# A change to a kernel

A Trainium2 kernel in Tile. Each change is traced through the code before it is run; then its result is given, and at the end why.

## The inputs

From the reference program:

~~~python
D_MODEL = 2048
BATCH = 1
SEQ = 256
DEPTH = 1
HEAD_DIM = 128
N_ATTN_HEADS = 8
ATTN_WIDTH = N_ATTN_HEADS * HEAD_DIM
CONV_CHANNELS = D_MODEL - ATTN_WIDTH
CONV_GROUPS = 8
MIX_WIDTH = ATTN_WIDTH + CONV_CHANNELS
IN_COLS = 3 * ATTN_WIDTH + 2 * CONV_CHANNELS
MOBA_BLOCK = 256
MOBA_TOPK = 3
Q_CHUNK = 64
CONV_WIDTH = 31
D_FF = 4 * D_MODEL
RMS_EPS = 1e-6
LN_EPS = 1e-5
kernel_name = 'hybrid_moba_conformer_layer'
_drawn_inputs = setup_inputs
def setup_inputs(seed: int = 0) -> dict:
    key = jax.random.key(seed)
    ks = jax.random.split(key, 14)
    f32 = jnp.float32
    def nrm(k, shape, scale):
        return jax.random.normal(k, shape, f32) * scale
    def gain(k, shape):
        return 1.0 + 0.02 * jax.random.normal(k, shape, f32)
    return {
        'x': nrm(ks[0], (BATCH, SEQ, D_MODEL), 1.0),
        'g_mix_pre': gain(ks[1], (DEPTH, D_MODEL)),
        'w_in': nrm(ks[2], (DEPTH, D_MODEL, IN_COLS), D_MODEL ** -0.5),
        'b_glu': nrm(ks[3], (DEPTH, 2 * CONV_CHANNELS), 0.02),
        'w_dw': nrm(ks[4], (DEPTH, CONV_WIDTH, CONV_CHANNELS), CONV_WIDTH ** -0.5),
        'b_dw': nrm(ks[5], (DEPTH, CONV_CHANNELS), 0.02),
        'ln_conv_g': gain(ks[6], (DEPTH, CONV_CHANNELS)),
        'ln_conv_b': nrm(ks[7], (DEPTH, CONV_CHANNELS), 0.02),
        'w_out': nrm(ks[8], (DEPTH, MIX_WIDTH, D_MODEL), MIX_WIDTH ** -0.5),
        'g_mix_post': gain(ks[9], (DEPTH, D_MODEL)),
        'g_ffn_pre': gain(ks[10], (DEPTH, D_MODEL)),
        'w_ff1': nrm(ks[11], (DEPTH, D_MODEL, D_FF), D_MODEL ** -0.5),
        'w_ff2': nrm(ks[12], (DEPTH, D_FF, D_MODEL), D_FF ** -0.5),
        'g_ffn_post': gain(ks[13], (DEPTH, D_MODEL)),
    }
def setup_inputs(seed=0):
    import zlib
    import numpy as np
    out = dict(_drawn_inputs(seed))
    spreads = {}
    factors = {'g_mix_pre': 3.007,
     'b_glu': 3.7,
     'ln_conv_g': 12.554,
     'ln_conv_b': 13.633,
     'g_mix_post': 3.733,
     'g_ffn_pre': 13.565,
     'g_ffn_post': 17.232,
     'b_dw': 5.899}
    for name, (base, spread) in spreads.items():
        noise = np.random.default_rng([zlib.crc32(name.encode()), seed]).standard_normal(out[name].shape)
        drawn = base * np.exp(spread * noise) if base else spread * noise
        out[name] = __import__('jax').numpy.asarray(drawn.astype(out[name].dtype))
    for name, factor in factors.items():
        out[name] = (out[name] * factor).astype(out[name].dtype)
    return out
~~~

## The kernel

This version passes the check below. Lines that stand in the diff are not repeated here, as marked.

~~~python
from collections import deque
from contextlib import ExitStack
import concourse.bass as bass
import concourse.tile as tile
from concourse import mybir
from concourse.masks import make_identity
from concourse._compat import with_exitstack
F32 = mybir.dt.float32
F32R = mybir.dt.float32r
BF16 = mybir.dt.bfloat16
AF = mybir.ActivationFunctionType
ALU = mybir.AluOpType
AX = mybir.AxisListType
P = 128
S = 256
NT = S // P
D = 2048
KD = D // P
AW = 1024
NH = 8
HD = 128
CC = 1024
GC = CC // P
CW = 31
PAD = CW - 1
FF = 8192
G = 512
CH = 1024
RMS_EPS = 1e-6
LN_EPS = 1e-5
MASKED = -1e36
@with_exitstack
def tile_hybrid_layer(
# ... lines 34 to 57 stand in the diff
    stat = ctx.enter_context(tc.tile_pool(name="stat", bufs=2))
    pmain = ctx.enter_context(tc.tile_pool(name="pmain", bufs=2, space=bass.MemoryType.PSUM))
    paux = ctx.enter_context(tc.tile_pool(name="paux", bufs=4, space=bass.MemoryType.PSUM))
    def aux(name):
        return paux.tile([P, G], F32, tag="aux", name=name)
    def acc():
        return pmain.tile([P, 2, G], F32, tag="mm", name="mm")
    due = {}
    filler = deque()
    clock = [0]
    rate = [4]
    def later(n, fn, *args):
        due.setdefault(clock[0] + n, deque()).append((fn, args))
    def tick():
        clock[0] += 1
        for fn, args in due.pop(clock[0], ()):
            fn(*args)
# ... lines 75 to 87 stand in the diff
        eng = nc.vector
        if pool_lo[0] and clock[0] % pool_lo[0] == 0:
            eng = nc.gpsimd
        eng.tensor_sub(lo[:, :n], raw[:, :n], hi[:, :n].bitcast(F32))
        return view(hi), view(lo)
    def mm_rows(ps, a, ak, t, wh, wl, nk, first, last):
# ... lines 94 to 123 stand in the diff
                o = ps[:, b, :].rearrange("p (h s) -> p h s", h=2)
                cs = slice(b * P, (b + 1) * P)
                st, en = first and j == 0, last and j == nk - 1
                low = lambda: nc.tensor.matmul(o[:, 0, tok], wl[:, j, cs], a[:, ak + j, 0, tok],
                                               start=False, stop=False)
                if en:
                    low()
# ... lines 131 to 158 stand in the diff
        nc.scalar.activation(tb, ps[:, :, S:], AF.Copy)
        z = pool.tile([P, 2, S], F32, tag="z", name="z", bufs=2)
        nc.vector.tensor_add(z, ps[:, :, :S], tb)
        return z
    def over(a, n):
        return a[:, None, :].to_broadcast([P, n, S])
    def rsqrt_row(ss, prev4, name):
        v4 = stat.tile([P, 1], F32, name=f"v4_{name}")
        nc.vector.tensor_scalar(v4, ss, 4.0 / D, prev4, op0=ALU.mult, op1=ALU.add)
        y = stat.tile([P, 1], F32, name=f"y_{name}")
        nc.scalar.activation(y, ss, AF.Sqrt, scale=4.0 / D, bias=prev4)
        nc.vector.reciprocal(y, y)
        t = stat.tile([P, 1], F32, name=f"t_{name}")
        nc.vector.tensor_scalar(t, v4, y, y, op0=ALU.mult, op1=ALU.mult)
        yn = stat.tile([P, 1], F32, name=f"yn_{name}")
        nc.vector.tensor_scalar_mul(yn, y, -1.0)
        r = stat.tile([P, 1], F32, name=f"r_{name}")
        nc.vector.tensor_scalar(r, t, -3.0, yn, op0=ALU.add, op1=ALU.mult)
        return r
    def sums_before(cols, n, name):
        s = stat.tile([P, 1], F32, name=f"sb_{name}")
        nc.vector.reduce_sum(s, cols[:, :n], axis=AX.X)
        p4 = stat.tile([P, 1], F32, name=f"p4_{name}")
        nc.vector.tensor_scalar(p4, s, 4.0 / D, 4.0 * RMS_EPS, op0=ALU.mult, op1=ALU.add)
        return p4
    def square_sum(dst, src):
        junk = stat.tile([P, G], BF16, name="junk", bufs=1)
        nc.scalar.activation(junk[:, :src.shape[-1]], src, AF.Square, accum_out=dst)
    def token_rows(rs, dst):
        p = aux("prow")
# ... lines 189 to 291 stand in the diff
                filler.append(tap(g + b, k) if k else first(g + b))
    def gate_out(ps, g, sig):
        z = merged(ph1, ps)
        nc.gpsimd.tensor_mul(z, z, over(Rx, 2))
        for b in range(2):
            nc.scalar.activation(sig[:, b, :], z[:, b, :], AF.Sigmoid, bias=col("bglu", GC + g + b))
    def value_out(ps, g, sig):
        z = merged(ph1, ps)
        nc.gpsimd.tensor_mul(z, z, over(Rx, 2))
        for b in range(2):
            nc.vector.scalar_tensor_tensor(hpad[:, g + b, PAD:], z[:, b, :], col("bglu", g + b),
                                           sig[:, b, :], op0=ALU.add, op1=ALU.mult)
# ... lines 304 to 321 stand in the diff
        nc.gpsimd.tensor_mul(tt, z, over(R, 2))
        return tt
    def scores(pair, qT, kT, pT):
        sc = ph1.tile([P, 2, 3 * P], F32, tag="sc", name="sc", bufs=2)
        mx = stat.tile([P, 2, 2], F32, name="mx")
        sm = stat.tile([P, 2, 2], F32, name="sm")
        for h in range(2):
            p = aux("psc")
            nc.tensor.matmul(p[:, :P], qT[:, h, :P], kT[:, h, :P], start=True, stop=True)
            nc.tensor.matmul(p[:, P:3 * P], qT[:, h, P:], kT[:, h, :], start=True, stop=True)
            slope = 2.0 ** (-8.0 * (2 * pair + h + 1) / NH)
            nc.vector.scalar_tensor_tensor(sc[:, h, :], dist, slope, p[:, :3 * P],
                                           op0=ALU.mult, op1=ALU.add)
        nc.vector.reduce_max(mx[:, :, 0], sc[:, :, :P], axis=AX.X)
        nc.vector.reduce_max(mx[:, :, 1], sc[:, :, P:], axis=AX.X)
        nc.vector.tensor_scalar_mul(mx, mx, -1.0)
        parts = [(h, t, sc[:, h, :P] if t == 0 else sc[:, h, P:]) for h in range(2) for t in range(NT)]
        for h, t, s in parts:
            nc.scalar.activation(s, s, AF.Exp, bias=mx[:, h, t:t + 1], accum_out=sm[:, h, t:t + 1])
# ... lines 341 to 347 stand in the diff
            for j in range(3):
                nc.tensor.transpose(p[:, j * P:(j + 1) * P], sc[:, h, j * P:(j + 1) * P], ident)
            nc.scalar.activation(pT[:, h, :], p[:, :3 * P], AF.Copy)
    def split(dst, kb, n, src):
        hi = dst[:, kb:kb + n, 0, :]
        nc.scalar.activation(hi, src, AF.Copy)
        nc.vector.tensor_sub(dst[:, kb:kb + n, 1, :], src, hi.bitcast(F32))
    def values(half, pTs, v):
        for b in range(2):
            p = aux("pav").rearrange("p (j s) -> p j s", j=2)
            for j in range(2):
                h = 2 * b + j
                hs = slice(h * HD, (h + 1) * HD)
# ... lines 361 to 398 stand in the diff
        tn = lnt("tn")
        nc.vector.tensor_mul(tn, rs, rs)
        nc.vector.tensor_mul(tn, tn, v1)
        nc.vector.tensor_scalar(tn, tn, -0.5, 1.5, op0=ALU.mult, op1=ALU.add)
        nc.vector.tensor_mul(rs, rs, tn)
        nc.vector.tensor_mul(y, y, over(rs, GC))
        for g in range(GC):
            last = nc.scalar.activation(ysq[:, g, :], y[:, g, :], AF.Silu,
# ... lines 407 to 432 stand in the diff
            square_sum(ssq[t][:, c:c + 1], pc[:, t, :])
            nc.gpsimd.tensor_mul(pc[:, t, :], pc[:, t, :], gbc_mix[:, c * G:(c + 1) * G])
    part.append(mg)
    p4m = [None] * NT
# ... lines 437 to 457 stand in the diff
            square_sum(ss[:, c:c + 1], xs[:, t, c * G:(c + 1) * G])
        tot = stat.tile([P, 1], F32, name="toth")
# ... lines 460 to 472 stand in the diff
    KQ = QF // P
    ssf = [stat.tile([P, 4], F32, name=f"ssf{t}") for t in range(NT)]
    p4f = [None] * NT
    def relu_squared(ps, ua, kb):
        z = merged(ph2, ps)
        t = ph2.tile([P, 2, S], F32, name="rl", bufs=2)
        nc.vector.scalar_tensor_tensor(t, z, 0.0, over(Rf, 2), op0=ALU.max, op1=ALU.mult)
# ... lines 480 to 492 stand in the diff
    gbc_ffn = ph2.tile([P, D], F32, name="gbc_ffn")
    nc.gpsimd.dma_start(gbc_ffn, g_ffn_post.to_broadcast([P, D]))
# ... lines 495 to 501 stand in the diff
        for c in range(4):
            cs = slice(c * G, (c + 1) * G)
            nc.vector.scalar_tensor_tensor(fp[:, t, cs], fp[:, t, cs], r, xs[:, t, cs],
                                           op0=ALU.mult, op1=ALU.add)
            nc.sync.dma_start(out2[t * P:(t + 1) * P, cs], fp[:, t, cs])
    def before_out():
        for t in range(NT):
            p4f[t] = sums_before(ssf[t], 3, f"f{t}")
    for q in range(NQ):
# ... lines 511 to 528 stand in the diff
            nc.vector.tensor_add(fc, ps, fc)
            if end:
                for t in range(NT):
# ... lines 532 to 541 stand in the diff
    import concourse.tile as _tile
    from concourse import mybir as _mybir
# ... lines 544 to 551 stand in the diff
    args.append(nc.dram_tensor("out_0_dram", (1, S, D), F32, kind="ExternalOutput").ap())
    with _tile.TileContext(nc) as tc:
        tile_hybrid_layer(tc, *args)
    r = _run(nc, [arrays], core_ids=[0])
    return r.results[0]["out_0_dram"]
~~~

## The check

Each version is built for the chip and then run in the instruction-level simulator with its race detector on. The run must end, and the outputs must be finite and agree with the reference within bounds. A version can fail by a data race, a semaphore race, a deadlock, NaN or inf, wrong values, a read of memory that it has not written, or a refusal by the build. The simulator fills memory that was never written with NaN and refuses most reads of bytes that still belong to an earlier tile. Tile gives a tile its slot at its first write; tiles of one tag take their slots in the order in which the code first writes them, while other ready work may be reordered; a deadlock over slots is found when the kernel is built.

## Change 1, to the kernel above

~~~diff
--- before.py
+++ after.py
@@ -34,24 +34,15 @@
     ctx: ExitStack,
     tc: tile.TileContext,
     x: bass.AP,
-    g_mix_pre: bass.AP,
-    w_in: bass.AP,
-    b_glu: bass.AP,
-    w_dw: bass.AP,
-    b_dw: bass.AP,
-    ln_conv_g: bass.AP,
-    ln_conv_b: bass.AP,
-    w_out: bass.AP,
+    xt: bass.AP,
+    vecs: bass.AP,
+    weights: bass.AP,
     g_mix_post: bass.AP,
-    g_ffn_pre: bass.AP,
-    w_ff1: bass.AP,
-    w_ff2: bass.AP,
     g_ffn_post: bass.AP,
     out: bass.AP,
 ):
     nc = tc.nc
     x2, out2 = x[0], out[0]
-    w_in, w_out, w_ff1, w_ff2 = w_in[0], w_out[0], w_ff1[0], w_ff2[0]
     const = ctx.enter_context(tc.tile_pool(name="const", bufs=1))
     wpool = ctx.enter_context(tc.tile_pool(name="wpool", bufs=1))
     apool = ctx.enter_context(tc.tile_pool(name="apool", bufs=1))
@@ -75,13 +66,15 @@
         for _ in range(min(rate[0], len(filler))):
             filler.popleft()()
     pool_lo = [0]
-    def load_w(w, k0, nk, c0, width):
+    words = [0]
+    def load_w(nk, width):
         n = nk * width
+        chunk, at = divmod(words[0], CH)
+        words[0] += n
         def view(t):
             return t[:, :n].rearrange("p (k c) -> p k c", k=nk)
         raw = wpool.tile([P, CH], F32, tag="raw", name="raw", bufs=RAW_BUFS)
-        nc.sync.dma_start(
-            view(raw), w[k0 * P:(k0 + nk) * P, c0:c0 + width].rearrange("(k p) c -> p k c", p=P))
+        nc.sync.dma_start(raw[:, :n], weights[chunk, :, at:at + n])
         hi = wpool.tile([P, CH], F32R, tag="whi", name="whi", bufs=SPLIT_BUFS)
         lo = wpool.tile([P, CH], F32R, tag="wlo", name="wlo", bufs=SPLIT_BUFS)
         nc.scalar.activation(hi[:, :n], raw[:, :n], AF.Copy)
@@ -94,30 +87,33 @@
         tok = slice(t * P, (t + 1) * P)
         for j in range(nk):
             h, l = a[:, ak + j, 0, tok], a[:, ak + j, 1, tok]
-            nc.tensor.matmul(ps[:, t, :], h, wh[:, j, :], start=first and j == 0, stop=False)
-            nc.tensor.matmul(ps[:, t, :], h, wl[:, j, :], start=False, stop=False)
-            nc.tensor.matmul(ps[:, t, :], l, wh[:, j, :], start=False, stop=last and j == nk - 1)
-    def group_rows(w, wk0, c0, a, ak0, nk, stagger=0, parts=None, on_first=None):
+            nc.tensor.matmul(ps, h, wh[:, j, :], start=first and j == 0, stop=False)
+            nc.tensor.matmul(ps, h, wl[:, j, :], start=False, stop=False)
+            nc.tensor.matmul(ps, l, wh[:, j, :], start=False, stop=last and j == nk - 1)
+    def group_rows(a, ak0, nk, stagger=0, on_first=None, during=()):
         ps = acc()
-        parts = parts or [(wk0, ak0, nk)]
-        chunks = [(wk + k, ak + k) for wk, ak, n in parts for k in range(0, n, 2)]
+        pt = [ps[:, t, :] for t in range(NT)]
+        if stagger:
+            pt[1] = acc()[:, 1, :]
         held = []
-        for c, (wk, ak) in enumerate(chunks):
-            wh, wl = load_w(w, wk, 2, c0, G)
-            first, last = c == 0, c == len(chunks) - 1
-            mm_rows(ps, a, ak, 0, wh, wl, 2, first, last)
-            if c >= len(chunks) - stagger:
-                held.append((ak, wh, wl, first, last))
+        for k in range(0, nk, 2):
+            wh, wl = load_w(2, G)
+            first, last = k == 0, k == nk - 2
+            mm_rows(pt[0], a, ak0 + k, 0, wh, wl, 2, first, last)
+            if k >= nk - 2 * stagger:
+                held.append((ak0 + k, wh, wl, first, last))
             else:
-                mm_rows(ps, a, ak, 1, wh, wl, 2, first, last)
+                mm_rows(pt[1], a, ak0 + k, 1, wh, wl, 2, first, last)
             if not (last and held):
                 tick()
         if held:
-            on_first(ps)
-            for ak, wh, wl, first, last in held:
-                mm_rows(ps, a, ak, 1, wh, wl, 2, first, last)
+            on_first(pt[0])
+            for n, (ak, wh, wl, first, last) in enumerate(held):
+                mm_rows(pt[1], a, ak, 1, wh, wl, 2, first, last)
+                if n < len(during):
+                    during[n]()
                 tick()
-        return ps
+        return pt[1] if stagger else ps
     def mm_cols(ps, a, ak, wh, wl, nk, first, last, tok=slice(0, S)):
         for j in range(nk):
             for b in range(2):
@@ -131,28 +127,25 @@
                 nc.tensor.matmul(o[:, :, tok], wh[:, j, cs], a[:, ak + j, :, tok], start=st, stop=en)
                 if not en:
                     low()
-    def group_cols(w, c0, a, sizes=(4, 4, 4, 4), before=None, stagger=False, between=None):
+    def group_cols(a, sizes=(4, 4, 4, 4), before=None, during=None):
         ps = acc()
         k, held = 0, []
         for c, nk in enumerate(sizes):
             if before:
                 before(c)
-            wh, wl = load_w(w, k, nk, c0, 2 * P)
+            wh, wl = load_w(nk, 2 * P)
             args = (ps, a, k, wh, wl, nk, k == 0, k + nk == KD)
             k += nk
-            if stagger:
+            if during:
                 mm_cols(*args, tok=slice(0, P))
                 held.append(args)
-                if c < len(sizes) - 1:
-                    tick()
+                during[c]()
             else:
                 mm_cols(*args)
                 tick()
-        if stagger:
-            between()
-            for args in held:
-                mm_cols(*args, tok=slice(P, S))
-                tick()
+        for args in held:
+            mm_cols(*args, tok=slice(P, S))
+            tick()
         return ps
     def merged(pool, ps):
         tb = pool.tile([P, 2, S], F32, tag="tb", name="tb", bufs=2)
@@ -189,103 +182,85 @@
         for t in range(NT):
             nc.tensor.transpose(p[:, t * P:(t + 1) * P], rs[t].to_broadcast([P, P]), ident)
         nc.vector.tensor_copy(dst, p[:, :S])
-    vec = const.tile([80, P], F32, name="vec")
-    rows = {}
-    at = 0
-    for name, src, n in (
-        ("gmix", g_mix_pre, KD), ("gffn", g_ffn_pre, KD), ("bglu", b_glu, 2 * GC),
-        ("bdw", b_dw, GC), ("lng", ln_conv_g, GC), ("lnb", ln_conv_b, GC),
-    ):
-        nc.scalar.dma_start(vec[at:at + n, :], src[0].rearrange("(r c) -> r c", c=P))
-        rows[name] = at
-        at += n
-    nvec = at
+    cols = const.tile([P, NVEC], F32, name="cols")
+    nc.gpsimd.dma_start(cols, vecs)
     ident = const.tile([P, P], F32, name="ident")
     make_identity(nc, ident)
-    pv = aux("pvec")
-    nc.tensor.transpose(pv[:, :nvec], vec[:nvec, :], ident[:nvec, :nvec])
-    cols = const.tile([P, 80], F32, name="cols")
-    nc.vector.tensor_copy(cols[:, :nvec], pv[:, :nvec])
     def col(name, j):
-        return cols[:, rows[name] + j:rows[name] + j + 1]
-    xs = apool.tile([P, NT, D], F32, name="xs")
-    xa = apool.tile([P, KD, 2, S], F32R, tag="a", name="xa")
-    def load_x(q):
-        for t in range(NT):
-            nc.sync.dma_start(xs[:, t, q * G:(q + 1) * G], x2[t * P:(t + 1) * P, q * G:(q + 1) * G])
+        return cols[:, VEC_AT[name] + j:VEC_AT[name] + j + 1]
+    def tap_col(g, k):
+        return col("taps", g * CW + k)
     def halves(dst, kb, src, gname, tok=slice(0, S)):
         nc.scalar.activation(dst[:, kb, 0, tok], src, AF.Copy, scale=col(gname, kb))
         nc.vector.scalar_tensor_tensor(dst[:, kb, 1, tok], src, col(gname, kb),
                                        dst[:, kb, 0, tok].bitcast(F32),
                                        op0=ALU.mult, op1=ALU.subtract)
-    def x_quarter(q):
-        for half in range(2):
-            pt = aux("pt")
-            for j in range(2):
-                kb = 4 * q + 2 * half + j
-                for t in range(NT):
-                    nc.tensor.transpose(pt[:, j * S + t * P:j * S + (t + 1) * P],
-                                        xs[:, t, kb * P:(kb + 1) * P], ident)
-            for j in range(2):
-                halves(xa, 4 * q + 2 * half + j, pt[:, j * S:(j + 1) * S], "gmix")
+    xa = apool.tile([P, KD, 2, S], F32R, tag="a", name="xa")
     p1 = ExitStack()
     ph1 = p1.enter_context(tc.tile_pool(name="ph1", bufs=1))
-    mean_w = const.tile([P, P], F32, name="mean_w")
-    nc.gpsimd.memset(mean_w, 1.0 / CC)
+    xsq = []
+    def x_piece(k0, nk):
+        xr = wpool.tile([P, CH], F32, tag="raw", name="xr", bufs=RAW_BUFS)
+        v = xr[:, :nk * S].rearrange("p (k s) -> p k s", k=nk)
+        nc.sync.dma_start(v, xt[:, k0:k0 + nk, :])
+        for j in range(nk):
+            halves(xa, k0 + j, v[:, j, :], "gmix")
+        sq = ph1.tile([P, 4, S], F32, tag=("v", "pT")[k0 // 4 % 2], name="xsq", bufs=2)
+        nc.gpsimd.tensor_mul(sq[:, :nk, :], v, v)
+        xsq.append(sq[:, :nk, :])
+    ones = const.tile([P, P], F32, name="ones")
+    nc.gpsimd.memset(ones, 1.0)
     eps4 = const.tile([P, 1], F32, name="eps4")
     nc.gpsimd.memset(eps4, 4.0 * RMS_EPS)
-    one = const.tile([P, 1], F32, name="one")
-    nc.gpsimd.memset(one, 1.0)
-    hpad = ph1.tile([P, GC, S + PAD], F32, name="hpad")
+    yx = apool.tile([P, GC * (2 * S + PAD)], F32, tag="yx", name="yx")
+    hpad = yx[:, :GC * (S + PAD)].rearrange("p (g s) -> p g s", g=GC)
+    y = yx[:, GC * (S + PAD):].rearrange("p (g s) -> p g s", g=GC)
     nc.gpsimd.memset(hpad[:, :, :PAD], 0.0)
-    y = ph1.tile([P, GC, S], F32, tag="yc", name="y")
     ma = ph1.tile([P, KD, 2, S], F32R, name="ma")
     Rx = const.tile([P, S], F32, name="Rx")
     Rq = const.tile([P, S], F32, name="Rq")
     r_x = []
+    def lnt(name):
+        return ph1.tile([P, S], F32, tag="lnt", name=name, bufs=4)
     def x_scales():
-        for t in range(NT):
-            ss = stat.tile([P, 4], F32, name="ssx")
-            for c in range(4):
-                square_sum(ss[:, c:c + 1], xs[:, t, c * G:(c + 1) * G])
-            tot = stat.tile([P, 1], F32, name="totx")
-            nc.vector.reduce_sum(tot, ss, axis=AX.X)
-            r_x.append(rsqrt_row(tot, eps4, f"x{t}"))
+        tot = lnt("totx")
+        for n, sq in enumerate(xsq):
+            d = lnt("dx") if n else tot
+            nc.vector.reduce_sum(d, sq.rearrange("p k s -> p s k"), axis=AX.X)
+            if n:
+                nc.gpsimd.tensor_add(tot, tot, d)
+        later(1, x_columns, tot)
+    def x_columns(tot):
+        p = aux("pss")
+        for t in range(NT):
+            nc.tensor.matmul(p[:, t:t + 1], tot[:, t * P:(t + 1) * P], ones[:, :1], start=True, stop=True)
+        for t in range(NT):
+            ss = stat.tile([P, 1], F32, name="ssx")
+            nc.vector.tensor_copy(ss, p[:, t:t + 1])
+            r_x.append(rsqrt_row(ss, eps4, f"x{t}"))
         later(1, x_rows)
     def x_rows():
         token_rows(r_x, Rx)
         nc.vector.tensor_scalar_mul(Rq, Rx, HD ** -0.5)
-    taps = const.tile([P, GC, CW], F32, name="taps")
     dist = const.tile([P, 3 * P], F32, name="dist")
-    gbc_mix = apool.tile([P, D], F32, tag="gbc", name="gbc_mix")
-    def tables():
-        dw_rows = ph1.tile([CW, CC], F32, tag="v", name="dw_rows", bufs=2)
-        nc.gpsimd.dma_start(dw_rows, w_dw[0])
-        pw = aux("pw")
-        for g in range(GC):
-            nc.tensor.transpose(pw[:, g * 32:g * 32 + CW], dw_rows[:, g * P:(g + 1) * P],
-                                ident[:CW, :CW])
-        nc.vector.tensor_copy(taps, pw[:, :GC * 32].rearrange("p (g k) -> p g k", k=32)[:, :, :CW])
+    def distances():
         nc.gpsimd.iota(dist[:, :P], pattern=[[1, P]], base=0, channel_multiplier=-1,
                        allow_small_or_imprecise_dtypes=True)
         nc.gpsimd.iota(dist[:, P:], pattern=[[1, 2 * P]], base=-P, channel_multiplier=-1,
                        allow_small_or_imprecise_dtypes=True)
-        dmask = ph1.tile([P, 3 * P], F32, tag="pT", name="dmask", bufs=2)
+        dmask = ph1.tile([P, 3 * P], F32, tag="sc", name="dmask", bufs=2)
         nc.gpsimd.tensor_scalar(dmask, dist, 0.0, MASKED, op0=ALU.is_gt, op1=ALU.mult)
         nc.gpsimd.tensor_add(dist, dist, dmask)
-        nc.gpsimd.dma_start(gbc_mix, g_mix_post.to_broadcast([P, D]))
+    first_sizes = (1, 1, 2, 4, 4, 4)
     def x_before(c):
-        if c in (0, 3, 4, 5):
-            q = (0, None, None, 1, 2, 3)[c]
-            load_x(q)
-            x_quarter(q)
+        x_piece(sum(first_sizes[:c]), first_sizes[c])
     def tap_work(g):
         def first(g):
             return lambda: nc.vector.tensor_scalar(
-                y[:, g, :], hpad[:, g, :S], taps[:, g, 0:1], col("bdw", g), op0=ALU.mult, op1=ALU.add)
+                y[:, g, :], hpad[:, g, :S], tap_col(g, 0), col("bdw", g), op0=ALU.mult, op1=ALU.add)
         def tap(g, k):
             return lambda: nc.vector.scalar_tensor_tensor(
-                y[:, g, :], hpad[:, g, k:k + S], taps[:, g, k:k + 1], y[:, g, :],
+                y[:, g, :], hpad[:, g, k:k + S], tap_col(g, k), y[:, g, :],
                 op0=ALU.mult, op1=ALU.add)
         for k in range(CW):
             for b in range(2):
@@ -304,18 +279,16 @@
         tap_work(g)
     for i in range(4):
         sig = ph1.tile([P, 2, S], F32, tag="sig", name="sig")
-        c0 = 3 * AW + i * 2 * P
         if i == 0:
-            ps = group_cols(w_in, c0 + CC, xa, sizes=(1, 1, 2, 4, 4, 4), before=x_before)
+            ps = group_cols(xa, sizes=first_sizes, before=x_before)
             x_scales()
             tick()
-            tables()
-            pool_lo[0] = 4
+            distances()
+            later(2, gate_out, ps, 0, sig)
+            pool_lo[0] = POOL_LO
         else:
-            ps = group_cols(w_in, c0 + CC, xa)
-        later(1, gate_out, ps, 2 * i, sig) if i == 0 else gate_out(ps, 2 * i, sig)
-        ps = group_cols(w_in, c0, xa)
-        value_out(ps, 2 * i, sig)
+            gate_out(group_cols(xa), 2 * i, sig)
+        value_out(group_cols(xa), 2 * i, sig)
     def head_cols(ps, R, tag):
         z = merged(ph1, ps)
         tt = ph1.tile([P, 2, S], F32, tag=tag, name=tag)
@@ -341,7 +314,7 @@
         nc.vector.reciprocal(sm, sm)
         for h, t, s in parts:
             nc.vector.tensor_scalar_mul(s, s, sm[:, h, t:t + 1])
-        later(2, weights_t, sc, pT)
+        later(3, weights_t, sc, pT)
     def weights_t(sc, pT):
         for h in range(2):
             p = aux("ppt")
@@ -361,38 +334,23 @@
                 nc.tensor.matmul(p[:, j, :], v[:, 0, hs], pTs[b][:, j, :2 * P], start=True, stop=False)
                 nc.tensor.matmul(p[:, j, P:], v[:, 1, hs], pTs[b][:, j, 2 * P:], start=False, stop=True)
             split(ma, 4 * half + 2 * b, 2, p)
-    for half in range(2):
-        pTs = []
-        for b in range(2):
-            c0 = half * G + b * 2 * P
-            qT = head_cols(group_cols(w_in, c0, xa), Rq, "qT")
-            kT = head_cols(group_cols(w_in, AW + c0, xa), Rx, "kT")
-            pT = ph1.tile([P, 2, 3 * P], F32, tag="pT", name="pT", bufs=2)
-            pTs.append(pT)
-            later(2, scores, 2 * half + b, qT, kT, pT)
-        ps = group_rows(w_in, 0, 2 * AW + half * G, xa, 0, KD)
-        v = ph1.tile([P, NT, G], F32, tag="v", name="v", bufs=2)
-        for t in range(NT):
-            nc.scalar.activation(v[:, t, :], ps[:, t, :], AF.Copy, scale=r_x[t])
-        later(1, values, half, pTs, v)
-    def lnt(name):
-        return ph1.tile([P, S], F32, tag="lnt", name=name, bufs=4)
     def channel_mean(src, name):
         tot = lnt(f"tot_{name}")
         nc.vector.reduce_sum(tot, src.rearrange("p g s -> p s g"), axis=AX.X)
         p = aux(f"pm_{name}")
-        nc.tensor.matmul(p[:, :S], mean_w, tot, start=True, stop=True)
+        nc.tensor.matmul(p[:, :S], ones, tot, start=True, stop=True)
         return p[:, :S]
     ysq = hpad[:, :, :S]
     def ln_1():
         assert not filler
-        mu = channel_mean(y, "mu")
+        mu = lnt("mu")
+        nc.vector.tensor_scalar_mul(mu, channel_mean(y, "mu"), 1.0 / CC)
         nc.vector.tensor_sub(y, y, over(mu, GC))
         nc.scalar.activation(ysq, y, AF.Square)
     def ln_2():
         var = channel_mean(ysq, "var")
         v1 = lnt("v1")
-        nc.vector.tensor_scalar_add(v1, var, LN_EPS)
+        nc.vector.tensor_scalar(v1, var, 1.0 / CC, LN_EPS, op0=ALU.mult, op1=ALU.add)
         rs = lnt("rs")
         nc.scalar.activation(rs, v1, AF.Sqrt)
         nc.vector.reciprocal(rs, rs)
@@ -407,26 +365,45 @@
                                         bias=col("lnb", g), scale=col("lng", g))
         with tc.issue_after(last.ins):
             warm = stat.tile([P, 1], F32, name="warm")
-            nc.scalar.activation(warm, one, AF.Sqrt)
+            nc.scalar.activation(warm, eps4, AF.Sqrt)
         for b in range(4):
             split(ma, GC + 2 * b, 2, ysq[:, 2 * b:2 * b + 2, :])
-    mg = ph1.tile([P, NT, G], F32, tag="yc", name="mg3")
+    def ln_when_ready():
+        if filler:
+            later(1, ln_when_ready)
+        else:
+            ln_1()
+            later(4, ln_2)
+    for half in range(2):
+        pTs = []
+        for b in range(2):
+            qT = head_cols(group_cols(xa), Rq, "qT")
+            kT = head_cols(group_cols(xa), Rx, "kT")
+            pT = ph1.tile([P, 2, 3 * P], F32, tag="pT", name="pT", bufs=2)
+            pTs.append(pT)
+            later(3, scores, 2 * half + b, qT, kT, pT)
+        if half:
+            later(1, ln_when_ready)
+        ps = group_rows(xa, 0, KD)
+        v = ph1.tile([P, NT, G], F32, tag="v", name="v", bufs=2)
+        for t in range(NT):
+            nc.scalar.activation(v[:, t, :], ps[:, t, :], AF.Copy, scale=r_x[t])
+        later(1, values, half, pTs, v)
+    gbc_mix = ph1.tile([P, D], F32, name="gbc_mix")
+    nc.gpsimd.dma_start(gbc_mix, g_mix_post.to_broadcast([P, D]))
     part = []
     for c in range(3):
-        if c == 1:
-            later(1, ln_1)
-            later(5, ln_2)
-        ps = group_rows(w_out, 0, c * G, ma, 0, NH)
-        if c < 2:
-            pc = ph1.tile([P, NT, G], F32, tag="v", name="part", bufs=2)
-        else:
-            pc = ph1.tile([P, NT, G], F32, tag="part", name="part")
+        ps = group_rows(ma, 0, NH)
+        pc = ph1.tile([P, NT, G], F32, tag="v" if c < 2 else "pT", name="part", bufs=2)
         nc.scalar.activation(pc, ps, AF.Copy)
         part.append(pc)
     pool_lo[0] = 0
+    mg = ph1.tile([P, NT, G], F32, tag="pT", name="mg", bufs=2)
+    xs = apool.tile([P, NT, D], F32, tag="yx", name="xs")
+    nc.sync.dma_start(xs, x2.rearrange("(t p) d -> p t d", p=P))
     ssq = [stat.tile([P, 4], F32, name=f"ssq{t}") for t in range(NT)]
     for c in range(3):
-        ps = group_rows(w_out, NH, c * G, ma, NH, GC)
+        ps = group_rows(ma, NH, GC)
         pc = part[c]
         nc.vector.tensor_add(pc, ps, pc)
         for t in range(NT):
@@ -437,21 +414,21 @@
     ha = apool.tile([P, KD, 2, S], F32R, tag="a", name="ha")
     r_f = [None] * NT
     def mix_scale(t, ps):
-        square_sum(ssq[t][:, 3:4], ps[:, t, :])
-        nc.vector.tensor_mul(mg[:, t, :], ps[:, t, :], gbc_mix[:, 3 * G:])
+        square_sum(ssq[t][:, 3:4], ps)
+        nc.vector.tensor_mul(mg[:, t, :], ps, gbc_mix[:, 3 * G:])
         return rsqrt_row(ssq[t][:, 3:4], p4m[t], f"m{t}")
-    def hidden(t, r):
+    def hidden(t, r, c):
+        hs = xs[:, t, c * G:(c + 1) * G]
+        nc.vector.scalar_tensor_tensor(hs, part[c][:, t, :], r, hs, op0=ALU.mult, op1=ALU.add)
+    def hidden_t(t, c):
         tok = slice(t * P, (t + 1) * P)
-        for c in range(4):
-            hs = xs[:, t, c * G:(c + 1) * G]
-            nc.vector.scalar_tensor_tensor(hs, part[c][:, t, :], r, hs, op0=ALU.mult, op1=ALU.add)
-            for half in range(2):
-                pt = aux("pt")
-                for j in range(2):
-                    kb = 4 * c + 2 * half + j
-                    nc.tensor.transpose(pt[:, j * P:(j + 1) * P], xs[:, t, kb * P:(kb + 1) * P], ident)
-                for j in range(2):
-                    halves(ha, 4 * c + 2 * half + j, pt[:, j * P:(j + 1) * P], "gffn", tok)
+        for half in range(2):
+            pt = aux("pt")
+            for j in range(2):
+                kb = 4 * c + 2 * half + j
+                nc.tensor.transpose(pt[:, j * P:(j + 1) * P], xs[:, t, kb * P:(kb + 1) * P], ident)
+            for j in range(2):
+                halves(ha, 4 * c + 2 * half + j, pt[:, j * P:(j + 1) * P], "gffn", tok)
     def hidden_scale(t):
         ss = stat.tile([P, 4], F32, name="ssh")
         for c in range(4):
@@ -460,13 +437,21 @@
         nc.vector.reduce_sum(tot, ss, axis=AX.X)
         r_f[t] = rsqrt_row(tot, eps4, f"h{t}")
     def first_tokens(ps):
-        hidden(0, mix_scale(0, ps))
+        r = mix_scale(0, ps)
+        for c in range(4):
+            hidden(0, r, c)
     def before_last():
         for t in range(NT):
             p4m[t] = sums_before(ssq[t], 3, f"m{t}")
     later(2, before_last)
-    ps = group_rows(w_out, 0, 3 * G, ma, 0, KD, stagger=HOLD, on_first=first_tokens)
-    r_m1 = mix_scale(1, ps)
+    idle = lambda: None
+    ps1 = group_rows(ma, 0, KD, stagger=HOLD, on_first=first_tokens,
+                     during=(idle, idle, lambda: hidden_t(0, 0), lambda: hidden_t(0, 1)))
+    r_m1 = mix_scale(1, ps1)
+    for c in range(4):
+        hidden(1, r_m1, c)
+    for c in range(2, 4):
+        hidden_t(0, c)
     Rf = const.tile([P, S], F32, name="Rf")
     NQ = 4
     QF = FF // NQ
@@ -480,13 +465,16 @@
         nc.scalar.activation(ua[:, kb:kb + 2, 0, :], t, AF.Square)
         nc.gpsimd.tensor_mul(t, t, t)
         nc.vector.tensor_sub(ua[:, kb:kb + 2, 1, :], t, ua[:, kb:kb + 2, 0, :].bitcast(F32))
-    def second_tokens():
-        hidden(1, r_m1)
-        later(1, hidden_scale, 0)
-        later(2, hidden_scale, 1)
-        later(3, token_rows, r_f, Rf)
-    pool_lo[0] = 1
-    ps_first = group_cols(w_ff1, 0, ha, stagger=True, between=second_tokens)
+    def second_tokens(*cs):
+        def run():
+            for c in cs:
+                hidden_t(1, c)
+        return run
+    pool_lo[0] = POOL_FIRST
+    later(3, hidden_scale, 0)
+    later(4, hidden_scale, 1)
+    later(6, token_rows, r_f, Rf)
+    ps_first = group_cols(ha, during=(idle, idle, second_tokens(0), second_tokens(1, 2, 3)))
     pool_lo[0] = 0
     p1.close()
     ph2 = ctx.enter_context(tc.tile_pool(name="ph2", bufs=1))
@@ -495,7 +483,7 @@
     fp = ph2.tile([P, NT, D], F32, name="fp")
     def out_scale(t, ps):
         fc = fp[:, t, 3 * G:]
-        nc.vector.tensor_add(fc, ps[:, t, :], fc)
+        nc.vector.tensor_add(fc, ps, fc)
         square_sum(ssf[t][:, 3:4], fc)
         nc.vector.tensor_mul(fc, fc, gbc_ffn[:, 3 * G:])
         r = rsqrt_row(ssf[t][:, 3:4], p4f[t], f"f{t}")
@@ -511,18 +499,18 @@
         ua = ph2.tile([P, KQ, 2, S], F32R, tag="ua", name="ua")
         for c in range(QF // (2 * P)):
             first = q == 0 and c == 0
-            ps = ps_first if first else group_cols(w_ff1, q * QF + c * 2 * P, ha)
+            ps = ps_first if first else group_cols(ha)
             relu_squared(ps, ua, 2 * c)
         for c in range(4):
             end = q == NQ - 1
             fc = fp[:, :, c * G:(c + 1) * G]
             if end and c == 3:
                 later(1, before_out)
-                ps = group_rows(w_ff2, q * KQ, c * G, ua, 0, KQ, stagger=HOLD,
+                ps = group_rows(ua, 0, KQ, stagger=HOLD,
                                 on_first=lambda ps: out_scale(0, ps))
                 out_scale(1, ps)
                 continue
-            ps = group_rows(w_ff2, q * KQ, c * G, ua, 0, KQ)
+            ps = group_rows(ua, 0, KQ)
             if q == 0:
                 nc.scalar.activation(fc, ps, AF.Copy)
                 continue
@@ -532,10 +520,47 @@
                     square_sum(ssf[t][:, c:c + 1], fc[:, t, :])
                     nc.gpsimd.tensor_mul(fc[:, t, :], fc[:, t, :], gbc_ffn[:, c * G:(c + 1) * G])
 RAW_BUFS = 4
-SPLIT_BUFS = 4
+SPLIT_BUFS = 6
 HOLD = 4
-_INS = ["x", "g_mix_pre", "w_in", "b_glu", "w_dw", "b_dw", "ln_conv_g", "ln_conv_b", "w_out",
-        "g_mix_post", "g_ffn_pre", "w_ff1", "w_ff2", "g_ffn_post"]
+POOL_LO = 4
+POOL_FIRST = 2
+_VECS = (("gmix", KD), ("gffn", KD), ("bglu", 2 * GC), ("bdw", GC), ("lng", GC), ("lnb", GC),
+         ("taps", GC * CW))
+VEC_AT = {n: sum(c for _, c in _VECS[:i]) for i, (n, _) in enumerate(_VECS)}
+NVEC = sum(c for _, c in _VECS)
+def _layout(i):
+    import numpy as np
+    def block(w, k0, nk, c0, width):
+        n = CH // width
+        b = w[k0 * P:(k0 + nk) * P, c0:c0 + width].reshape(nk // n, n, P, width)
+        return b.transpose(0, 2, 1, 3).reshape(nk // n, P, CH)
+    w_in, w_out, w_ff1, w_ff2 = (np.asarray(i[n])[0] for n in ("w_in", "w_out", "w_ff1", "w_ff2"))
+    W = 2 * P
+    b = []
+    for g in range(4):
+        b += [block(w_in, 0, KD, 3 * AW + CC + g * W, W), block(w_in, 0, KD, 3 * AW + g * W, W)]
+    for h in range(2):
+        for p in range(2):
+            b += [block(w_in, 0, KD, s * AW + h * G + p * W, W) for s in range(2)]
+        b.append(block(w_in, 0, KD, 2 * AW + h * G, G))
+    b += [block(w_out, k0, NH, c * G, G) for k0 in (0, NH) for c in range(3)]
+    b.append(block(w_out, 0, KD, 3 * G, G))
+    for q in range(4):
+        b += [block(w_ff1, 0, KD, q * D + c * W, W) for c in range(D // W)]
+        b += [block(w_ff2, q * KD, KD, c * G, G) for c in range(4)]
+    def columns(v):
+        return np.asarray(v).reshape(-1, P).T
+    taps = np.asarray(i["w_dw"])[0].reshape(CW, GC, P).transpose(2, 1, 0).reshape(P, GC * CW)
+    vecs = [columns(i[n]) for n in ("g_mix_pre", "g_ffn_pre", "b_glu", "b_dw", "ln_conv_g", "ln_conv_b")]
+    x = np.asarray(i["x"])
+    return {
+        "x": x,
+        "xt": x[0].T.reshape(KD, P, S).transpose(1, 0, 2),
+        "vecs": np.concatenate(vecs + [taps], axis=1),
+        "weights": np.concatenate(b),
+        "g_mix_post": np.asarray(i["g_mix_post"]),
+        "g_ffn_post": np.asarray(i["g_ffn_post"]),
+    }
 def kernel(**inputs):
     import numpy as _np
     import concourse.bacc as _bacc
@@ -544,8 +569,8 @@
     from concourse.bass_utils import run_bass_kernel_spmd as _run
     nc = _bacc.Bacc("TRN2", target_bir_lowering=False, num_devices=1)
     arrays, args = {}, []
-    for name in _INS:
-        a = _np.ascontiguousarray(inputs[name])
+    for name, a in _layout(inputs).items():
+        a = _np.ascontiguousarray(a)
         arrays[f"in_{name}_dram"] = a
         args.append(nc.dram_tensor(f"in_{name}_dram", a.shape, _mybir.dt.from_np(a.dtype),
                                    kind="ExternalInput").ap())
~~~

### Trace

1. The hunks in order.
   - Arguments become `xt`, `vecs`, `weights`.
   - `load_w(nk, width)` reads a running word stream in `raw`.
   - `mm_rows` takes a bank. `group_rows` takes a second `acc()` when staggered.
   - `group_cols` swaps `stagger/between` for `during[c]()`.
   - `cols` is loaded by DMA. `x_piece` loads `xt` into tag `raw` and squares into tags `v`/`pT`.
   - `ones` replaces `mean_w`. `hpad` and `y` share `yx`. `x_scales`/`x_columns` use tag `lnt`.
   - `dmask` moves to tag `sc`. Delays of `gate_out`, `scores` and `weights_t` change. `ln_when_ready` is new.
   - `gbc_mix` moves to `ph1`, `part` 2 and `mg` to `pT`, and `xs` takes `yx`.
   - `hidden` and `hidden_t` are split, `second_tokens` is rewritten, and the deferred calls have delays 3, 4 and 6. `SPLIT_BUFS` becomes 6. `_layout` is new.

2. Does the weight stream match? At width 256, `block` packs 4 row blocks per 1024 words. Sizes 1, 1, 2 give `at` = 0, 256, 512 in chunk 0, then whole chunks. At width 512 two row blocks fill a chunk. The order is gate, value ×4; q, k, q, k, v per half; `w_out` top three, bottom three, last column; then per quarter 8 blocks of `w_ff1` and 4 of `w_ff2`. The calls run in that order. The stream agrees.

3. PSUM: `pmain` holds two tiles of two banks, `paux` four, so eight in all. A staggered `group_rows` uses both `pmain` slots, bank 0 of one and bank 1 of the other. The group before it is drained by `tensor_add(pc, ps, pc)` or the `fc` addition, neither of which needs the new group. The consumers now get `pt[0]` and `pt[1]` as [P, G]. No cycle, and the readers see only written banks.

4. Do the `xsq` tiles fit their slots? k0 = 0, 1, 2, 4, 8, 12 gives tags v, v, v, pT, v, pT. Four `v` tiles share two slots, and their readers come after all six pieces in the code. The third waits for the reduce of the first. That reduce needs only its own square and an `lnt` slot, so it can be scheduled ahead as ready work. In `lnt`, `tot` stays live while `dx` 1 to 5 use the other three slots from a free pool, each freed by its add. No cycle follows.

5. Are Rx and the statistics ready? With clock c at `x_scales`, the explicit tick c+1 runs `x_columns`, c+2 runs `x_rows`, and `later(2, gate_out...)` after that tick fires at c+3. Rx is written first. In `x_columns`, `tot` [128 channels, 128 tokens] times `ones[:, :1]` gives [128, 1] token sums. Its second `start=True` clears bits but not data, as the Trainium skill (PSUM) states, so column 0 remains readable.

6. Is the filler empty before `yx` is reused? Each i adds 62 taps and 8 ticks remove 32: 62, 92, 122, 152 after the four values. Half 0 has 24 ticks and removes 96, leaving 56. Fourteen ticks of half 1 clear these. `ln_when_ready` fires at tick 17 of half 1, and `ln_2` at tick 21, before the rows end at 24. So `xs` is first written after `ln_2` in the code, and its slot can be released.

7. Attention timing: from half start, pair 0 ends at 8, scores at 11, `weights_t` at 14. The next `qT` is written after 12. Pair 1 ends at 16, scores at 19, `weights_t` at 22, values at 25. Each reader precedes the next writer of its slot in the code, `pT` having two slots.

8. Space needs bytes. Const: 1280 + 512 + 512 + 32 + 3072 + 1536 = 6944. `wpool`: 16 × 4096 = 65536. `apool`: 32768 + 17344 = 50112. `ph1`: v 8192, pT 8192, sc 6144, ma 32768, lnt 4096, sig 2048, tb 4096, z 4096, qT/kT 4096, gbc 8192 = 81920. That is 204512. `stat` adds `junk` 1024 and roughly 57 small tags × 2 × 32 = 3648, about 209200 against about 208 KiB. It fits, assuming the left-out lines add no large tile.

9. Mix end: `before_last` fires at the second tick of the last `w_out` group, before `on_first`. The four hidden(0, r, c) calls precede `hidden_t(0, ...)`. `hidden_t(0, 0)` and `(0, 1)` run within `during`, and 2 and 3 follow. The second token half is transposed by `second_tokens(0)` and `(1, 2, 3)`, before the held matmuls of tokens P:S. `ha` is written before each read.

10. Is Rf written before its first read? The new lines are `later(3, hidden_scale, 0)`, `later(4, hidden_scale, 1)`, `later(6, token_rows, r_f, Rf)`. Let the clock be C. `ps_first = group_cols(ha, during=...)` follows directly. Its four trips take `if during:`, which does `mm_cols`, `held.append`, `during[c]()`, with no tick. The removed branch had `if c < len(sizes) - 1: tick()`, three ticks. `idle` and `run` do not tick either, nor do `load_w` and `mm_cols`.

11. The held loop ticks once per entry: C+1, C+2, C+3 (hidden_scale 0), C+4 (hidden_scale 1). The call returns at C+4, with `token_rows` still due at C+6. Next, q = 0, c = 0 has `ps = ps_first if first else group_cols(ha)`, with no tick, then `relu_squared(ps, ua, 2 * c)` at once. That body reads `over(Rf, 2)` in `scalar_tensor_tensor(t, z, 0.0, ...)`.

12. Could another line write Rf first? Rf is `const.tile([P, S], F32, name="Rf")`, and the printed lines write it only through `token_rows(r_f, Rf)`, whose `tensor_copy(dst, p[:, :S])` comes on the second tick of the next `group_cols`. A dependency tracker sees this as a read followed by a write, so reordering cannot put the copy first. In the previous version `between()` scheduled `token_rows` at +3 with four ticks following, so it ran inside the group. Here the delay of 6 exceeds the 4 ticks left.

13. Weighing: steps 2 to 9 leave no fault; the `xsq` slots were the tightest place and close by reordering. Step 11 holds on every schedule: the first `relu_squared` takes Rf from a tile that nothing has written. The forecast is a failure as a read of unwritten memory. NaN would only be its consequence, and a refusal or stall at build over the slotless tile is the lesser alternative.

Verdict before the run: it reads memory that it has not written, or goes out of bounds (chance of passing: 4 in 100).

### Result

The version read memory that it had not written, or went out of bounds.

~~~text
RuntimeError: Attempt to read data for sbuf tensor Rf_3218 (id: 489) accessed memory that's uninitialized
~~~

## Trying a fix

Step 11 found this fault: `Rf_3218` in the message is its `Rf`, read by `relu_squared` at C+4 while `token_rows` is due at C+6. The write must fall within those four ticks, after both `hidden_scale` calls. Delay 4 supplies that and keeps `during`.

~~~diff
--- before.py
+++ after.py
@@ -474,5 +474,5 @@
     later(3, hidden_scale, 0)
     later(4, hidden_scale, 1)
-    later(6, token_rows, r_f, Rf)
+    later(4, token_rows, r_f, Rf)
     ps_first = group_cols(ha, during=(idle, idle, second_tokens(0), second_tokens(1, 2, 3)))
     pool_lo[0] = 0
~~~

At C+4 `due` holds `hidden_scale` for token half 1 and then `token_rows`, in the order of the `later` calls, so both entries of `r_f` are set and `Rf` is written before `relu_squared` is traced. No tile is added and no space changes. The remaining risk is a fault that the early stop hid: wrong values from the weight stream or the last staggered group. The traced order makes that unlikely. Chance of passing: 90 in 100.

The patched version passed the check.

The pass confirms that writing `Rf` on the last held tick, after both `hidden_scale` calls, cures the fault; values and space held too, so nothing behind the early stop remained for the check. The patched version was not run on a chip. That the write must fall within the four ticks is too strict: by the code, a direct call of `token_rows(r_f, Rf)` between the return of `ps_first` and the first `relu_squared` would also put the write first. It gives up the later slot: the transposes in `token_rows` now come in the code before the next group's matmuls, directly after the second `hidden_scale`.

## Why change 1 failed

The code and the check decide the case: the call order fixes a read before its first write, no reordering may pass that, and the simulator refuses this read of bytes never written. Before the change, the ticks left after `between()` outnumbered the longest delay, which protected the read.

A chip would be harmed: by the code, the first two 128-row blocks of `ua` would be computed with whatever bytes the slot of `Rf` held. That is not run.

The trace in hindsight. The forecast was right. Steps 10 to 12 decided it, and they hold. Recounted: filler 62, 92, 122, 152, then 56 after half 0; `ln_1` at tick 17 and `ln_2` at 21; 204512 bytes before `stat`. The result settles step 13's doubt, since the build accepted the tile and the simulator stopped on the read. The patched version keeps the layout of steps 2 to 9, so its pass bears out, in the simulator, the weight stream, the reuse of slots and that the space suffices. Step 8 used a rough count of `stat` tags, and its reserve about left-out lines was not needed: every marked line stands in the diff. `rate` is set once, to 4, so the count in step 6 rests on printed lines.

To carry over. When deferred calls run on a tick counter and a change alters their delays or removes ticks, count the ticks between scheduling the writer and the first read of its result. The writer must run before that read in the code; where both are due on one tick, the order of the `later` calls decides.
